# A change to a kernel

A Trainium2 kernel in raw Bass. Each change is traced through the code before it is run; then its result is given, and at the end why.

## The inputs

From the reference program:

~~~python
D_MODEL = 2048
BATCH = 1
SEQ = 256
DEPTH = 2
CHUNK = 64
N_MIXERS = 2
N_A = (DEPTH + N_MIXERS - 1) // N_MIXERS
N_B = DEPTH // N_MIXERS
NORM_EPS = 1e-6
SGU_BLOCK = 128
SGU_WIDTH = 2 * D_MODEL
SGU_GROUPS = 16
SGU_GROUP_DIM = SGU_WIDTH // SGU_GROUPS
MLA_HEADS = 16
Q_LORA_RANK = 448
KV_LORA_RANK = 512
QK_NOPE_DIM = 128
QK_ROPE_DIM = 64
V_HEAD_DIM = 128
MLA_WIDTH = MLA_HEADS * V_HEAD_DIM
ROPE_THETA = 10000.0
Q_BLOCK = 128
N_MIXERS_2 = 3
HEAD_DIM = 64
ROPE_DIM = HEAD_DIM // 4
ROPE_THETA_2 = 500000.0
NORM_EPS_2 = 1e-5
A_HEADS = D_MODEL // HEAD_DIM
A_KV_HEADS = A_HEADS // 8
A_GROUP = A_HEADS // A_KV_HEADS
A_WIDTH = A_HEADS * HEAD_DIM
A_KV_WIDTH = A_KV_HEADS * HEAD_DIM
A_IN = 2 * A_WIDTH + 2 * A_KV_WIDTH
A_WINDOW = 128
A_QBLOCK = 128
B_HEADS = D_MODEL // HEAD_DIM
B_KV_GROUPS = 4
B_GROUP = B_HEADS // B_KV_GROUPS
B_WIDTH = B_HEADS * HEAD_DIM
B_KV_WIDTH = B_KV_GROUPS * HEAD_DIM
B_N_BRANCH = 3
CMP_BLOCK = 32
CMP_STRIDE = 16
SLC_BLOCK = 64
def setup_inputs(seed=0):
    out = dict(first_inputs(seed))
    for name, value in second_inputs(seed + 1).items():
        if name != "x":
            out[name + "_2"] = value
    return out
def setup_inputs(seed=0):
    import zlib
    import numpy as np
    out = dict(_drawn_inputs(seed))
    spreads = {}
    factors = {'ada_b': 2.928,
     'sgu_norm_g': 5.804,
     'sgu_b_s': 4.799,
     'mla_q_norm_g': 8.0,
     'mla_kv_norm_g': 3.65,
     'norm_w_2': 8.0,
     'final_norm_w_2': 7.806,
     'a_sinks_2': 4.903,
     'b_cmp_k_pos_2': 8.0,
     'b_cmp_v_pos_2': 16.032}
    for name, (base, spread) in spreads.items():
        noise = np.random.default_rng([zlib.crc32(name.encode()), seed]).standard_normal(out[name].shape)
        drawn = base * np.exp(spread * noise) if base else spread * noise
        out[name] = __import__('jax').numpy.asarray(drawn.astype(out[name].dtype))
    for name, factor in factors.items():
        out[name] = (out[name] * factor).astype(out[name].dtype)
    return out
~~~

## The kernel

This version passes the check below. Parts that the changes do not touch are left out, as marked.

~~~python
from contextlib import ExitStack
import numpy as np
import concourse.bass as bass
from concourse import mybir
from concourse.alu_op_type import AluOpType as ALU
F32 = mybir.dt.float32
F32R = mybir.dt.float32r
I32 = mybir.dt.int32
ACT = mybir.ActivationFunctionType
AX = mybir.AxisListType.X
ds = bass.ds
P = 128
S = 256
TB = S // P
D = 2048
KT = D // P
NB = 512
# ... lines 18 to 24 stand in the diff
SGU_W = 2 * D
SGU_G = 16
# ... lines 27 to 32 left out
QL_P = QL // 4
HPP = 2
HD = 64
NKV = 4
# ... lines 37 to 40 left out
NCMP = (S - 32) // 16 + 1
CL, CS, CH = 32, 16, 256
ADA_C = 512
ADA_N = D // ADA_C
NEG = -1e30
# ... lines 46 to 60 left out
def shape_constants():
    q, k = np.arange(P)[:, None], np.arange(P)[None, :]
    f = np.float32
    add = lambda ok: np.where(ok, 0.0, NEG).astype(f)
    zero = np.zeros((P, P), f)
    chunk = add(k // 64 <= q // 64)
# ... lines 67 to 73 left out
    last = np.arange(NCMP) * CS + CL - 1
# ... lines 75 to 85 left out
def build(nc, T, stages=STAGES):
    es = ExitStack()
    with es:
        def sb(name, cols, dt=F32):
            return es.enter_context(nc.sbuf_tensor(name, [P, cols], dt))
        def sem(name):
            return es.enter_context(nc.semaphore(name))
        def sb_both(name, cols):
            at = -(-nc.sbuf_base // 32) * 32
            plain = sb(name, cols)
            return plain, nc.alloc_sbuf_tensor_at(name + "_r", [P, cols], F32R, offset=at)
        reg_a, reg_a_r = sb_both("reg_a", 2 * TB * D)
        reg_b, reg_b_r = sb_both("reg_b", 2 * TB * D)
        reg_h, reg_h_r = sb_both("reg_h", 2 * KT * S)
        reg_w, reg_w_r = sb_both("reg_w", RING * CHUNK_KT * NB)
        reg_raw = sb("reg_raw", RING * SPLIT_KT * NB)
        reg_c = sb("reg_c", 10465)
        cst_sb = sb("cst_sb", CONST_N)
        vec_sb = sb("vec_sb", VEC_N)
        small = sb("small", 640)
        ps = es.enter_context(nc.psum_tensor("ps", [P, 8, NB], F32))
        x_sb = reg_a[:, 0:TB * D].rearrange("p (t n) -> p t n", t=TB)
        y_sb = reg_a[:, TB * D:].rearrange("p (t n) -> p t n", t=TB)
        v_sb = reg_a[:, :].rearrange("p (t n) -> p t n", t=TB)
        x_sgu = reg_h[:, 0:TB * D].rearrange("p (t n) -> p t n", t=TB)
# ... lines 111 to 117 stand in the diff
        oT_mix = (kts(reg_b_r[:, 0:KT * S]), hT_lo)
        z_sb = reg_b[:, KT * S:].rearrange("p (t n) -> p t n", t=TB)
        ring = reg_w[:, :].rearrange("p (r k n) -> p r k n", r=RING, k=CHUNK_KT)
        raw_ring = reg_raw[:, :].rearrange("p (r k n) -> p r k n", r=RING, k=SPLIT_KT)
        split_ring = reg_w_r[:, :].rearrange("p (r e k n) -> p r e k n", r=RING, e=2, k=SPLIT_KT)
        ada0_buf = reg_b[:, :].rearrange("p (j n) -> p j n", j=4)
        ada_buf = reg_c[:, 0:4 * ADA_C].rearrange("p (j n) -> p j n", j=4)
        ada_acc = reg_c[:, 2048:6144]
        gate_g = sb("gate_g", D)
        def cst(name, lo=0, n=None):
            at, w = CONST_AT[name]
            return cst_sb[:, at + lo:at + lo + (w - lo if n is None else n)]
        def vec(name, lo=0, n=None):
            at, w = VEC_AT[name]
            return vec_sb[:, at + lo:at + lo + (w - lo if n is None else n)]
# ... lines 133 to 207 left out
        hidT = [ap.rearrange("p (k n) -> p k n", k=2)
                for ap in (cols(reg_c, 10240, 120), sb("hidden_v", 120)[:, :])]
        k_dup = [tn(cols(reg_c, 5120 + m * 1024, 1024)) for m in range(2)]
# ... lines 211 to 217 stand in the diff
        red = sm(TB * RD)
# ... lines 219 to 234 left out
        w_full = [sem(f"w_full{s}") for s in range(RING)]
        raw_full = [sem(f"raw_full{s}") for s in range(RING)]
        hi_done = sem("hi_done")
# ... lines 238 to 244 stand in the diff
        ada_full = [sem(f"ada_full{j}") for j in range(4)]
# ... lines 246 to 248 left out
        cols_done = sem("cols_done")
# ... lines 250 to 259 stand in the diff
        ms_done = sem("ms_done")
# ... lines 261 to 263 left out
        xT_free = [sem("xT_free0"), sem("xT_free1")]
# ... lines 265 to 272 left out
        y_done = sem("y_done")
# ... lines 274 to 280 stand in the diff
        cT_act = sem("cT_act")
# ... lines 282 to 304 left out
        class Mixer:
            def __init__(self, name, branches):
# ... lines 307 to 317 left out
                self.scores = sem(f"{name}_scores")
# ... lines 319 to 342 left out
        cmp_pv = sem("cmp_pv")
# ... lines 344 to 364 stand in the diff
            n_chunks = blocks * chunks
# ... lines 366 to 374 left out
        def block_done(name, b):
            return (b + 1) * chunks_per[name] + chunk_base[name]
        def filled(c_base, c):
            return 16 * (c_base // RING + c // RING + 1)
        def filled_at(c_base, c, j):
            if isinstance(c, int):
                return filled(c_base, c + j)
# ... lines 382 to 387 stand in the diff
            sp.dma_start(cst_sb[:, :], T["consts"]).then_inc(consts_in, 16)
            sp.dma_start(vec_sb[:, :], T["vecs"]).then_inc(consts_in, 16)
            sp.dma_start(x_sb, T["x"][0].rearrange("(t p) n -> p t n", p=P)).then_inc(x_in, 16)
            def chunk(c, src, rows=P, slot=None, dst=None):
                sp.wait_ge(w_used, c - RING + 1)
                if dst is None:
                    dst = ring[0:rows, slot, :, 0:src.shape[-1]]
                    src = src.rearrange("(k p) n -> p k n", p=rows)
                sp.dma_start(dst, src).then_inc(w_full[slot], 16)
            def raw_chunk(name, c, src, slot, first=False):
                if not first:
                    sp.wait_ge(lo_done, c + (split_base[name] - RING + 1))
                sp.dma_start(raw_ring[:, slot, :, 0:src.shape[-1]], src.rearrange("(k p) n -> p k n", p=P)
                             ).then_inc(raw_full[slot], 16)
            def stream(name, n0, n1, w, col0, cpb=SCPB, width=NB):
                def body(n):
                    for j in range(cpb):
                        raw_chunk(name, cpb * n + j, w[j * 256:(j + 1) * 256, ds(col0 + n * NB, width)], j % RING)
                if n1 - n0 == 1:
                    body(n0)
# ... lines 408 to 422 stand in the diff
            def ada0_tile(t, us, first=False):
                for u in us:
                    for m in range(2):
                        q = 2 * u + m
                        if not first:
                            sp.wait_ge(ada0_used, 4 * t + q - 3)
# ... lines 429 to 433 left out
            sp.dma_start(pos_i[:, :], T["pos"]).then_inc(pos_in, 16)
            sp.dma_start(sinks, T["a_sinks_2"][0:1, :].to_broadcast([P, NKV * HG])).then_inc(sinks_in, 16)
# ... lines 436 to 438 left out
            def uz_block(n):
                if not (isinstance(n, int) and n == 0):
                    sp.wait_ge(mix_done, n)
                sp.dma_start(w_cur, T["w_s"][:, ds(n * GPB * P, GPB * P)].rearrange("p (g n) -> p g n", g=GPB)
                             ).then_inc(wcur_in, 16)
                for part in range(2):
                    if part:
                        if not (isinstance(n, int) and n == 0):
                            sp.wait_ge(y_done, n)
# ... lines 448 to 456 left out
            if stages >= 2:
                stream("mla_in", 0, 6, T["mla_w_in"][0], 0)
                with sp.Fori(0, 4) as i:
                    for u in range(2):
                        pair = 2 * i + u
                        chunk(chunk_base["mla_heads"] + 2 * pair, T["mla_w_uq"][0][:, ds(pair * HPP * QKD, HPP * QKD)],
                              rows=QL_P, slot=2 * u)
                        chunk(chunk_base["mla_heads"] + 2 * pair + 1,
                              T["mla_w_ukv"][0][:, ds(pair * NB, NB)], slot=2 * u + 1)
                stream("mla_out", 0, 4, T["mla_w_out"][0], 0)
# ... lines 467 to 494 stand in the diff
            for tb in range(TB):
                if stages == 5:
                    sp.wait_ge(out_ready, tb + 1)
                sp.dma_start(T["out"][0][tb * P:(tb + 1) * P, :], (x_sb if stages < 5 else y_sb)[:, tb, :]
                             ).then_inc(out_in, 16)
            sp.wait_ge(out_in, 16 * TB)
        ADA_STAGES = ((0, 2 * D, 1), (1, 0, 0), (1, D, 1), (1, 2 * D, 0))
        @block.gpsimd
        def _(pool):
# ... lines 504 to 514 left out
            def init_acc(half, layer, col):
# ... lines 516 to 519 left out
                pool.dma_start(acc[0:1, :], T["ada_b"][layer:layer + 1, col:col + D]).then_inc(acc_init, 16)
            init_acc(0, 0, 0)
            init_acc(1, 0, D)
            pool.dma_start(gate_g[:, :], T["post_g"][0:1, :].to_broadcast([P, D])).then_inc(postg_in, 16)
# ... lines 524 to 534 left out
            pool.wait_ge(w_used, block_done("sgu_uz", 15))
            pool.dma_start(x_sgu, T["x"][0].rearrange("(t p) n -> p t n", p=P)).then_inc(x_back, 16)
# ... lines 537 to 542 stand in the diff
                               ).then_inc(gain_in, 16)
        N_NORMS = min(stages + 1, 5)
        @block.tensor
# ... lines 546 to 581 stand in the diff
            yT_parts = (parts((yT_hi, yT_hi))[0],
                        lambda k, tb: yT_lo[:, k // 4, k % 4 // 2, k % 2, tb * P:(tb + 1) * P])
            def norm_transpose(idx, kp):
                n = idx * KT // 2 + kp
                if n >= 2:
                    pe.wait_ge(xT_free[kp % 2], n // 2)
                for k in range(2):
                    for tb in range(TB):
                        f = (2 * kp + k) * P
                        mm = pe.matmul(ps[:, 6 + kp % 2, k * S + tb * P:k * S + (tb + 1) * P],
                                       x_sb[:, tb, f:f + P], diag[:, tb, :], start=True, stop=True)
                mm.then_inc(xT_done, 1)
# ... lines 594 to 618 left out
            for bank in range(2):
                pe.wait_ge(xT_free[bank], KT // 4)
# ... lines 621 to 662 left out
            if stages >= 2:
# ... lines 664 to 775 left out
                with pe.Fori(0, 3) as i:
                    for par in range(2):
                        heads(i, par)
                heads(3, 0)
                heads(3, 1, last=True)
                def out_blocks(name, pair):
                    lhs = parts(pair)
                    pe.wait_ge(proj_free, block_base[name])
                    with pe.Fori(0, 2) as i:
                        for u in range(2):
                            pe.wait_ge(proj_free, block_base[name] + 2 * i + max(u - 1, 0))
                            gemm_split(*lhs, 2 * u, name, 2 * SCPB * i + SCPB * u)
                pe.wait_ge(ogc_done, CREDIT["ogc_done"] + 8)
                out_blocks("mla_out", oT_mla)
            def kvz(m):
                name = m.name
                if m.branches == 1:
                    gemm_split(*hT_parts, 0, "a_kvz", 0, norm=2)
                    z_name, z_at = "a_kvz", 1
                else:
                    b0 = block_base["b_kv"]
                    for b in range(4):
                        if b >= 2:
                            pe.wait_ge(proj_free, b0 + b - 1)
                        gemm_split(*hT_parts, 2 * (b % 2), "b_kv", SCPB * b, width=NB if b < 3 else 96,
                                   norm=None if b else 3)
                    z_name, z_at = "b_z", 0
# ... lines 803 to 819 left out
                if m.branches == 2:
                    for c in range(2):
                        if c:
                            pe.wait_ge(c_copied, 1)
                        for g in range(NKV):
                            for tb in range(TB):
                                at = (g % 2) * S + tb * P
                                lo = (c * NKV + g) * P
# ... lines 828 to 830 left out
            def compress_w1(c):
                pe.wait_ge(unfolded, c + 1)
                if c:
                    pe.wait_ge(c_copied, 2)
# ... lines 835 to 841 stand in the diff
                                       start=(k == 0), stop=(k == CL // 2 - 1))
                    if k % 4 == 3:
                        mm.then_inc(w1_used, 1)
            def compress_w2(c):
                pe.wait_ge(gelu_done, c + 1)
# ... lines 847 to 858 left out
            def groups(m):
                name, NU = m.name + "_q", m.units
                b0 = block_base[name]
                is_b = m.branches == 2
                def rows(h):
                    return slice((h % 2) * HD, (h % 2 + 1) * HD)
                def scores(g, u):
# ... lines 866 to 871 left out
                    mm.then_inc(m.scores, 1)
# ... lines 873 to 879 left out
                def pv(g, u):
                    h, br = u % HG, u // HG
                    pe.wait_ge(m.ptc_dve if u % 2 else m.ptc_act, (NU // 2) * g + u // 2 + 2)
                    if h == 0:
                        pe.wait_ge(m.o_read, m.reads * (g + 1) + br + is_b)
                    src = raw[br + is_b]
                    v = lambda tb: src[:, tb, ds(NKV * HD + g * HD, HD)]
                    pt = probT2[u % 2]
                    pe.matmul(ps[:, 6, h * HD:(h + 1) * HD], pt[:, 0:P], v(0), start=True, stop=True)
# ... lines 889 to 909 stand in the diff
                    for bank in range(2):
                        pe.wait_ge((m.ptc_act, m.ptc_dve)[bank], (NU // 2) * g + 1)
                        pe.wait_ge(m.ogc_done, g + 1)
                        for j in range(2):
                            for tb in range(TB):
                                pair = 2 * bank + j
# ... lines 916 to 958 left out
                    for bank in range(2):
                        for j in range(2):
                            for tb in range(TB):
                                pair = 2 * bank + j
                                mm = pe.transpose(ps[:, 4 + bank, j * S + tb * P:j * S + (tb + 1) * P],
# ... lines 964 to 974 stand in the diff
                    compress_w2(1)
# ... lines 976 to 981 left out
                pe.wait_ge(m.ogc_done, NKV + 1)
            for m, idx in ((ma, 2), (mb, 3)):
                if m is not None:
                    norm_start(idx)
                    pe.wait_ge(proj_free, block_base["a_kvz" if idx == 2 else "b_kv"])
                    kvz(m)
                    if idx == 3:
                        compress_w1(0)
                    groups(m)
                    out_blocks(f"{m.name}_out", oT_mix)
        @block.scalar
        def _(act):
            act_n = [0]
            def norm_stats(idx):
# ... lines 996 to 1014 left out
            def split_chunk(name, c, j):
                g, slot = chunk_base[name], j % RING
                act.wait_ge(raw_full[slot], filled_at(split_base[name], c, j))
                if not (isinstance(c, int) and g + c + j < RING):
                    act.wait_ge(w_used, c + (g + j - RING + 1))
                act.activation(split_ring[:, slot, 0], raw_ring[:, slot], ACT.Copy).then_inc(hi_done, 1)
            def splits(name, c, n=SCPB, more=True, start=LEAD):
                for j in range(start, LEAD + n if more else n):
                    split_chunk(name, c, j)
# ... lines 1024 to 1045 left out
            def v_blocks(i, first=False):
                for u in range(2):
                    splits("sgu_v", 2 * SCPB * i + SCPB * u, start=HT_NEXT if first and not u else LEAD)
                    act.wait_ge(w_used, block_done("sgu_v", 2 * i + u))
# ... lines 1050 to 1171 left out
            def kvz(m):
                if m.branches == 1:
                    splits("a_kvz", 0, start=HT_NEXT)
                    act.wait_ge(w_used, block_done("a_kvz", 0))
                    act.activation(raw[0], ps[:, 0:2, :], ACT.Copy).then_inc(proj_free, 1)
                    z_name, z_at = "a_kvz", 1
                else:
                    for b in range(3):
                        splits("b_kv", SCPB * b, start=LEAD if b else HT_NEXT)
                        act.wait_ge(w_used, block_done("b_kv", b))
# ... lines 1182 to 1188 left out
                    splits("b_kv", 3 * SCPB)
                    act.wait_ge(w_used, block_done("b_kv", 3))
# ... lines 1191 to 1197 stand in the diff
                                   ).then_inc(proj_free, 1)
# ... lines 1199 to 1204 left out
                if m.branches == 2:
                    for c in range(2):
                        act.wait_ge(c_turned, c + 1)
                        for bank in range(2):
                            a = act.activation(kcT[c][:, 2 * bank:2 * bank + 2, :],
                                               ps[:, 6 + bank, :].rearrange("p (g s) -> p g s", g=2), ACT.Copy)
# ... lines 1211 to 1220 stand in the diff
                def q_copy(g):
                    act.wait_ge(w_used, block_done(name, g))
                    act.activation(q_grp, ps[:, 0:2, :], ACT.Copy).then_inc(proj_free, 1)
                def exps(g, u):
                    h, br = u % HG, u // HG
                    act.wait_ge(m.max_done, 2 + NU * g + u + 1)
                    for tb in range(TB):
                        n = tb * HG + h
                        blk = prob4[u % 4][:, tb * P:tb * P + (tb + 1) * P]
# ... lines 1230 to 1236 stand in the diff
                    if is_b:
                        act.wait_ge(cmp_shifted, g + 1)
                        act.activation(p_cmp, p_cmp, ACT.Exp, scale=SCALE2).then_inc(cmp_exp, 1)
# ... lines 1240 to 1245 stand in the diff
                                       ACT.Copy).then_inc(cmp_copied, 1)
                    for u in range(NU):
                        if u % 2 == 0:
                            act.wait_ge(m.pt_done, 4 + NU * g + u + 1)
                            act.wait_ge(m.pv_done, NU * g + u + 1)
                            act.activation(probT2[0], ps[:, 4, 0:SCW], ACT.Copy).then_inc(m.ptc_act, 1)
                        if u == NU - 2 and not last:
# ... lines 1253 to 1258 stand in the diff
                    act.wait_ge(m.ogt_done, 2 * g + 1)
                    for bank in range(2):
                        if bank:
                            act.wait_ge(m.ogt_done, 2 * g + 2)
                        act.activation(oT_mix[0][:, ds(4 * g + 2 * bank, 2), :],
# ... lines 1264 to 1274 stand in the diff
                    hT_copies(idx, ("a_kvz", "b_kv")[idx - 2])
# ... lines 1276 to 1283 stand in the diff
                        splits(name, SCPB * b, more=b < 3 or more_after.get(name, False))
                        if stages > idx + 1:
# ... lines 1286 to 1289 left out
        def _(dve):
# ... lines 1291 to 1302 left out
            def norm_x(idx, eps, final=False):
                dve.wait_ge(ssq_done, idx + 1)
                link(dve.tensor_reduce(rms[:, 0:TB], xsq.rearrange("p (t b) -> p t b", t=TB), AX, ALU.add))
                dve.tensor_scalar(rms[:, 0:TB], rms[:, 0:TB], 1.0 / D, eps, ALU.mult, ALU.add).then_inc(ms_done, 1)
# ... lines 1307 to 1317 left out
            def split_chunk(name, c, j):
                slot = j % RING
                dve.wait_ge(hi_done, c + (split_base[name] + j + 1))
                dve.tensor_tensor(split_ring[:, slot, 1], raw_ring[:, slot], split_ring[:, slot, 0].bitcast(F32),
                                  ALU.subtract).then_inc(lo_done, 1)
            def splits(name, c, n=SCPB, more=True, between=(), start=LEAD):
                between = list(between)
                todo = range(start, LEAD + n if more else n)
                for i, j in enumerate(todo):
                    split_chunk(name, c, j)
                    for _ in range(-(-len(between) // (len(todo) - i))):
                        between.pop(0)()
            def hT_copies(idx, name):
                for kp in range(KT // 2):
                    dve.wait_ge(hT_up, idx * KT // 2 + kp + 1)
                    pair = slice(2 * kp, 2 * kp + 2)
# ... lines 1334 to 1391 left out
            def v_blocks(i, first=False):
                for u in range(2):
                    t = 4 * i + 2 * u
                    splits("sgu_v", 2 * SCPB * i + SCPB * u, start=HT_NEXT if first and not u else LEAD,
                           between=ada_gemv(0, t) + ada_gemv(0, t + 1))
# ... lines 1397 to 1475 left out
            def copy_blocks(name, y):
                n = chunks_per[name]
                for b in range(4):
                    splits(name, n * b, n, more=b < 3 or more_after[name],
                           between=[f for t in range(4) for f in ada_gemv(3, 4 * b + t)] if name == "sgu_out" else ())
# ... lines 1481 to 1508 left out
            if stages >= 2:
# ... lines 1510 to 1567 left out
                def heads(i, par, last=False):
# ... lines 1569 to 1571 left out
                    for h in range(HPP):
# ... lines 1573 to 1575 left out
                        for tb in range(TB):
                            lo, hi = tb * P, tb * P + (tb + 1) * P
# ... lines 1578 to 1625 left out
            def rotation_angles():
                two_pi = 2 * np.pi
                parts, rest = [], two_pi
# ... lines 1629 to 1648 left out
                dve.tensor_scalar(turns, turns, -1.0, float(np.pi / 2), ALU.mult, ALU.add).then_inc(trig_in, 1)
# ... lines 1650 to 1663 left out
            def kvz(m):
                def keys(br):
                    src = raw[br + (m.branches == 2)]
                    dve.wait_ge(proj_free, block_base["a_kvz" if m.branches == 1 else "b_kv"] + br + m.branches)
# ... lines 1668 to 1673 left out
                z_name, z_at = ("a_kvz", 1) if m.branches == 1 else ("b_z", 0)
# ... lines 1675 to 1684 left out
                for b in range(2):
                    splits(z_name, SCPB * (b + z_at))
                for br in range(m.branches):
                    dve.wait_ge(m.k_turned, br + 1)
# ... lines 1689 to 1702 stand in the diff
                for a in range(2):
                    for e in range(2):
                        half, k = slice(e * HD, (e + 1) * HD), slice(a * CS // 2, (a + 1) * CS // 2)
# ... lines 1706 to 1710 left out
            def compressed():
# ... lines 1712 to 1714 left out
                dve.tensor_copy(vcmp[0:NCMP, :], ps[0:NCMP, 5, 0:NKV * HD]).then_inc(cmp_kv, 1)
                dve.wait_ge(cmp_kv, 1)
                link(dve.memset(kcmp_grp, 0.0))
            def groups(m):
                name, NU = m.name + "_q", m.units
                is_b = m.branches == 2
# ... lines 1721 to 1730 left out
                def softmax(g, u, step):
                    h = u % HG
                    dve.wait_ge(m.scores, 1 + NU * g + u + 1)
                    dve.wait_ge(m.pt_done, NU * g + u + 1)
                    take_waits()
                    for tb in range(TB):
                        n = tb * HG + h
                        lo, hi = tb * P, tb * P + (tb + 1) * P
# ... lines 1739 to 1744 left out
                def finish(g, read, step):
# ... lines 1746 to 1766 left out
                    if is_b and read:
                        step(dve.tensor_tensor(o_grp, o_grp, o_tmp, ALU.add))
                    if read == m.reads - 1:
                        dve.tensor_tensor(o_grp, o_grp, z_sb[:, :, ds(g * HW, HW)], ALU.mult).then_inc(m.og_done, 1)
# ... lines 1771 to 1779 stand in the diff
                    if is_b:
                        for e in range(2):
                            half = slice(e * HD, (e + 1) * HD)
# ... lines 1783 to 1791 left out
                    if is_b:
# ... lines 1793 to 1801 left out
                        dve.tensor_tensor(pc, pc, cm.rearrange("p (t h n) -> p t h n", t=TB, n=1)
                                          .to_broadcast([P, TB, HG, NCMP]), ALU.subtract).then_inc(cmp_shifted, 1)
# ... lines 1804 to 1810 left out
                    if is_b:
                        dve.wait_ge(cmp_exp, g + 1)
# ... lines 1813 to 1818 stand in the diff
                            dve.wait_ge(m.pv_done, NU * g + u + 1)
                            dve.tensor_copy(probT2[1], ps[:, 5, 0:SCW]).then_inc(m.ptc_dve, 1)
                        if u + 2 < NU:
# ... lines 1822 to 1827 stand in the diff
                                          .to_broadcast([P, TB, HG]), ALU.add).then_inc(m.sink_in, 1)
# ... lines 1829 to 1834 stand in the diff
                        v = dve.tensor_tensor(oT_mix[1][:, k, :], ps[:, 4 + bank, :].rearrange("p (j s) -> p j s", j=2),
                                              oT_mix[0][:, k, :].bitcast(F32), ALU.subtract)
                    v.then_inc(m.ogc_done, 1)
                    while k_at[0] < GROUP_STEPS:
                        k_at[0] += 1
                        dve.sem_inc(dve_step, 1)
# ... lines 1841 to 1854 stand in the diff
                name = f"{m.name}_out"
                for b in range(4):
                    splits(name, SCPB * b, more=b < 3 or more_after.get(name, False))
                    dve.wait_ge(w_used, block_done(name, b))
# ... lines 1859 to 1875 left out
def kernel(**inputs):
# ... lines 1877 to 1881 left out
    def columns(v, rows=P):
# ... lines 1883 to 1896 left out
    T = {n: nc.dram_tensor(n, v.shape, mybir.dt.from_np(v.dtype), kind="ExternalInput").ap()
         for n, v in arrays.items()}
    T["out"] = nc.dram_tensor("out", (1, S, D), F32, kind="ExternalOutput").ap()
# ... lines 1900 to 1902 left out
~~~

## The check

Each version is built for the chip and then run in the instruction-level simulator with its race detector on. The run must end, and the outputs must be finite and agree with the reference within bounds. A version can fail by a data race, a semaphore race, a deadlock, NaN or inf, wrong values, a read of memory that it has not written, or a refusal by the build. The simulator fills memory that was never written with NaN and refuses most reads of bytes that still belong to an earlier tile.

## Change 1, to the kernel above

~~~diff
--- before.py
+++ after.py
@@ -18,7 +18,6 @@
 CHUNK_KT = 4
 SPLIT_KT = 2
 RING = 4
-CPB = KT // CHUNK_KT
 SCPB = KT // SPLIT_KT
 LEAD = RING - 1
 HT_NEXT = KT // 2 + 1
@@ -111,7 +110,7 @@
         y_sgu = reg_h[:, TB * D:].rearrange("p (t n) -> p t n", t=TB)
         kts = lambda ap: ap.rearrange("p (k s) -> p k s", s=S)
         hT_hi, hT_lo = kts(reg_h_r[:, 0:KT * S]), kts(reg_h_r[:, KT * S:])
-        hT_lo_f, hT = kts(reg_h[:, KT * S:]), kts(reg_h[:, 0:KT * S])
+        hT_lo_f = kts(reg_h[:, KT * S:])
         yT_hi = kts(reg_b_r[:, :])
         yT_lo = reg_a_r[:, :].rearrange("p (a n j s) -> p n a j s", a=2, j=2, s=S)
         oT_mla = (hT_hi, hT_lo)
@@ -211,7 +210,7 @@
         kcT = [cols(r_, lo, 1024).rearrange("p (g s) -> p g s", g=NKV) for r_, lo in ((reg_c, 7168), (scr, 768))]
         unfold = [cols(reg_c, 8192 + m * 960, 960).rearrange("p (k g n) -> p k g n", k=CL // 2, g=NKV) for m in range(2)]
         kc_dup = tn(gate_g[:, :])
-        w1_ring = reg_raw[:, :].rearrange("p (r k n) -> p r k n", r=RING, k=4)
+        w1_ring = reg_b[:, 0:4096].rearrange("p (r k n) -> p r k n", r=RING, k=4)
         pos_i = es.enter_context(nc.sbuf_tensor("pos_i", [P, TB], I32))
         pos_f = sm(TB)
         ang = sm(TB * RD)
@@ -238,7 +237,6 @@
         lo_done = sem("lo_done")
         w_used = sem("w_used")
         hT_up = sem("hT_up")
-        hT_whole = sem("hT_whole")
         ada0_full = [sem(f"ada0_full{j}") for j in range(4)]
         ada0_used = sem("ada0_used")
         proj_free = sem("proj_free")
@@ -250,10 +248,8 @@
         aff_ready = sem("aff_ready")
         gate_rows = sem("gate_rows")
         gate_read = sem("gate_read")
-        gate_ready = sem("gate_ready")
         postg_in = sem("postg_in")
         dve_step = sem("dve_step")
-        act_step = sem("act_step")
         x_blk = sem("x_blk")
         out_ready = sem("out_ready")
         ssq_done = sem("ssq_done")
@@ -274,7 +270,6 @@
         yt_done = sem("yt_done")
         yT_up = sem("yT_up")
         yT_done = sem("yT_done")
-        craw_done = sem("craw_done")
         c_ssq = sem("c_ssq")
         c_normed = sem("c_normed")
         cT_turned = sem("cT_turned")
@@ -344,21 +339,19 @@
         c_turned = sem("c_turned")
         c_copied = sem("c_copied")
         unfolded = sem("unfolded")
-        w1_full = [sem(f"w1_full{j}") for j in range(RING)]
+        w1_full = [[sem(f"w1{c}_full{j}") for j in range(RING)] for c in "kv"]
         w1_used = sem("w1_used")
-        hid_done = sem("hid_done")
         gelu_done = sem("gelu_done")
         cmp_w2 = sem("cmp_w2")
         cmp_kv = sem("cmp_kv")
-        gates_done = sem("gates_done")
         ysq_done = sem("ysq_done")
         chunk_base, block_base, chunks_per, split_base, whole_base = {}, {}, {}, {}, {}
         c_at = b_at = s_at = 0
         for name, blocks, chunks, split in (
                 ("sgu_v", 8, SCPB, 1), ("sgu_uz", 16, SCPB, 1), ("sgu_out", 4, 2 * SCPB, 1),
                 ("mla_in", 6, SCPB, 1), ("mla_heads", 16, 1, 0), ("mla_out", 4, SCPB, 1),
-                ("a_kvz", 5, SCPB, 1), ("a_q", 4, CPB, 0), ("a_out", 4, SCPB, 1),
-                ("b_kv", 4, SCPB, 1), ("b_z", 4, SCPB, 1), ("b_q", 4, CPB, 0),
+                ("a_kvz", 5, SCPB, 1), ("a_q", 4, SCPB, 1), ("a_out", 4, SCPB, 1),
+                ("b_kv", 4, SCPB, 1), ("b_z", 4, SCPB, 1), ("b_q", 4, SCPB, 1),
                 ("b_out", 4, SCPB, 1)):
             chunk_base[name], block_base[name], chunks_per[name], split_base[name] = c_at, b_at, chunks, s_at
             whole_base[name] = c_at - s_at
@@ -382,6 +375,15 @@
             return c * 4 + (16 * (c_base // RING + j // RING + 1))
         CREDIT = {"ptc_act": 1, "ptc_dve": 1, "ogc_done": 1, "og_done": 1, "ada_used": ADA_N, "pt_done": 2, "pv_done": 1,
                   "ogt_done": 1}
+        SPLIT_AT = {1: {"start": (0,), "scores": (1,), 0: (2,), 1: (3,), 2: (4,), 4: (5,), "tail": (6, 7)},
+                    2: {"start": (0,), "scores": (1,), 0: (2,), 4: (3,), 8: (4,), 12: (5,), "tail": (6, 7)}}
+        def group_splits(m, g, split_chunk, last, tail_too):
+            def split_at(where):
+                if last or (where == "tail" and not tail_too):
+                    return
+                for i in SPLIT_AT[m.branches].get(where, ()):
+                    split_chunk(f"{m.name}_q", SCPB * (g + 1), 2 + LEAD + i)
+            return split_at
         block = es.enter_context(nc.Block())
         @block.sync
         def _(sp):
@@ -408,15 +410,6 @@
                 else:
                     with sp.Fori(n0, n1) as i:
                         body(i)
-            def stream_whole(name, w, between=None):
-                def body(n):
-                    for j in range(CPB):
-                        chunk(chunk_base[name] + CPB * n + j, w[j * 512:(j + 1) * 512, ds(n * NB, NB)], slot=j)
-                body(0)
-                if between is not None:
-                    between()
-                with sp.Fori(1, 4) as n:
-                    body(n)
             w_in = T["sgu_w_in"][0]
             for j in range(RING):
                 raw_chunk("sgu_v", j, w_in[j * 256:(j + 1) * 256, SGU_W:SGU_W + NB], j, first=True)
@@ -467,28 +460,22 @@
             if stages >= 3:
                 w = T["a_w_in_2"][0]
                 stream("a_kvz", 0, 5, w, D)
-                stream_whole("a_q", w)
+                stream("a_q", 0, 4, w, 0)
                 stream("a_out", 0, 4, T["a_w_out_2"][0], 0)
             if stages >= 4:
                 w = T["b_w_in_2"][0]
                 stream("b_kv", 0, 3, w, D)
                 stream("b_kv", 3, 4, w, D, width=96)
+                sp.wait_ge(w_used, chunk_base["b_kv"])
+                for j in range(RING):
+                    sp.dma_start(w1_ring[:, j], T["b_cmp_k_w1_2"][0][j * 512:(j + 1) * 512, :]
+                                 .rearrange("(k p) n -> p k n", p=P)).then_inc(w1_full[0][j], 16)
                 stream("b_z", 0, 4, w, D + 6 * NKV * HD + 96)
                 w2 = T["b_cmp_k_w2_2"][0].rearrange("(k p) n -> p k n", p=P)
                 for m in range(2):
                     sp.dma_start(w2k[:, :, m * HD:(m + 1) * HD], w2).then_inc(w2_in, 16)
                 sp.dma_start(w2v, T["b_cmp_v_w2_2"][0].rearrange("(k p) n -> p k n", p=P)).then_inc(w2_in, 16)
-                def w1(m, name):
-                    for j in range(RING):
-                        if m:
-                            sp.wait_ge(w1_used, j + 1)
-                        else:
-                            sp.wait_ge(lo_done, split_base["b_out"] - RING + 1 + j)
-                        sp.dma_start(w1_ring[:, j], T[name][0][j * 512:(j + 1) * 512, :]
-                                     .rearrange("(k p) n -> p k n", p=P)).then_inc(w1_full[j], 16)
-                w1(0, "b_cmp_k_w1_2")
-                stream_whole("b_q", w, between=lambda: w1(1, "b_cmp_v_w1_2"))
-                sp.wait_ge(w1_used, 2 * RING)
+                stream("b_q", 0, 4, w, 0)
                 stream("b_out", 0, 4, T["b_w_out_2"][0], 0)
             if stages < 5:
                 sp.wait_ge(*x_final(stages, 3))
@@ -537,6 +524,11 @@
             if stages >= 2:
                 pool.wait_ge(proj_free, block_base["sgu_out"] + 4)
                 pool.dma_start(gate_g[:, :], T["post_g"][1:2, :].to_broadcast([P, D])).then_inc(postg_in, 16)
+            if stages >= 4:
+                for j in range(RING):
+                    pool.wait_ge(w1_used, j + 1)
+                    pool.dma_start(w1_ring[:, j], T["b_cmp_v_w1_2"][0][j * 512:(j + 1) * 512, :]
+                                   .rearrange("(k p) n -> p k n", p=P)).then_inc(w1_full[1][j], 16)
             if stages >= 5:
                 pool.wait_ge(w_used, block_done("b_q", NKV - 1))
                 pool.dma_start(last_gain, T["final_norm_w_2"].rearrange("(a n) -> a n", a=1).to_broadcast([P, D])
@@ -546,36 +538,25 @@
         def _(pe):
             pe.wait_ge(consts_in, 32)
             pe.wait_ge(ones_set, 1)
-            def gemm_k(k, lhs, bank, c_base, c, n_k, width=NB, rows=P):
-                j = k // CHUNK_KT
-                slot = (c_base + c + j) % RING if isinstance(c, int) else j % RING
-                if k % CHUNK_KT == 0:
-                    pe.wait_ge(w_full[slot], filled_at(c_base, c, j))
+            def gemm_k(k, hi, lo, bank, name, c, n_k=KT, width=NB, norm=None):
+                j = k // SPLIT_KT
+                if k % SPLIT_KT == 0:
+                    pe.wait_ge(lo_done, c + (split_base[name] + j + 1))
+                    if norm is not None:
+                        pe.wait_ge(xT_free[j % 2], norm * KT // 4 + j // 2 + 1)
+                w_hi, w_lo = (split_ring[:, j % RING, e, k % SPLIT_KT, 0:width] for e in range(2))
                 for tb in range(TB):
-                    mm = pe.matmul(ps[:, bank + tb, 0:width], lhs[0:rows, k, tb * P:(tb + 1) * P],
-                                   ring[0:rows, slot, k % CHUNK_KT, 0:width], start=(k == 0), stop=(k == n_k - 1))
-                if k % CHUNK_KT == CHUNK_KT - 1:
+                    out = ps[:, bank + tb, 0:width]
+                    pe.matmul(out, hi(k, tb), w_hi, start=(k == 0), stop=False)
+                    pe.matmul(out, hi(k, tb), w_lo, start=False, stop=False)
+                    mm = pe.matmul(out, lo(k, tb), w_hi, start=False, stop=(k == n_k - 1))
+                if k % SPLIT_KT == SPLIT_KT - 1:
                     mm.then_inc(w_used, 1)
-            def gemm(lhs, bank, c_base, c, n_k=KT, width=NB, rows=P):
-                for k in range(n_k):
-                    gemm_k(k, lhs, bank, c_base, c, n_k, width, rows)
+                    if norm is not None and j + 2 < KT // 2:
+                        norm_transpose(norm, j + 2)
             def gemm_split(hi, lo, bank, name, c, n_k=KT, width=NB, norm=None):
                 for k in range(n_k):
-                    j = k // SPLIT_KT
-                    if k % SPLIT_KT == 0:
-                        pe.wait_ge(lo_done, c + (split_base[name] + j + 1))
-                        if norm is not None:
-                            pe.wait_ge(xT_free[j % 2], norm * KT // 4 + j // 2 + 1)
-                    w_hi, w_lo = (split_ring[:, j % RING, e, k % SPLIT_KT, 0:width] for e in range(2))
-                    for tb in range(TB):
-                        out = ps[:, bank + tb, 0:width]
-                        pe.matmul(out, hi(k, tb), w_hi, start=(k == 0), stop=False)
-                        pe.matmul(out, hi(k, tb), w_lo, start=False, stop=False)
-                        mm = pe.matmul(out, lo(k, tb), w_hi, start=False, stop=(k == n_k - 1))
-                    if k % SPLIT_KT == SPLIT_KT - 1:
-                        mm.then_inc(w_used, 1)
-                        if norm is not None and j + 2 < KT // 2:
-                            norm_transpose(norm, j + 2)
+                    gemm_k(k, hi, lo, bank, name, c, n_k, width, norm)
             def parts(pair):
                 return [lambda k, tb, t=t: t[:, k, tb * P:(tb + 1) * P] for t in pair]
             hT_parts = parts((hT_hi, hT_lo))
@@ -835,7 +816,7 @@
                 for k in range(CL // 2):
                     j = k // 4
                     if k % 4 == 0:
-                        pe.wait_ge(w1_full[j], 16 * (c + 1))
+                        pe.wait_ge(w1_full[c][j], 16)
                     for hh in range(2):
                         mm = pe.matmul(ps[:, 4 + 2 * c + hh, 0:NKV * NCMP], w1_ring[:, j, k % 4, hh * P:(hh + 1) * P],
                                        unfold[c][:, k, :, :].rearrange("p g n -> p (g n)"),
@@ -889,21 +870,21 @@
                     pe.matmul(ps[:, 7, h * HD:(h + 1) * HD], pt[:, P:2 * P], v(0), start=True, stop=False)
                     pe.matmul(ps[:, 7, h * HD:(h + 1) * HD], pt[:, 2 * P:3 * P], v(1),
                               start=False, stop=True).then_inc(m.pv_done, 1)
-                tail = 4 if is_b else 3
+                tail = 4
                 fill = {"start": 2, "turned": 1, "scores": 1}
-                fill.update({u: 1 for u in range(0, 14, 2)} if is_b else {0: 2, 1: 2, 2: 2, 3: 2, 4: 1})
+                fill.update({u: 1 for u in range(0, 14, 2)} if is_b else {0: 2, 1: 2, 2: 2, 3: 1, 4: 1})
                 if is_b:
                     fill["cmp"] = 1
                 assert tail + sum(fill.values()) == KT
                 def first_queries(g):
                     pe.wait_ge(proj_free, b0 + g)
                     for k in range(tail):
-                        gemm_k(k, hT, 0, whole_base[name], CPB * g, KT)
+                        gemm_k(k, *hT_parts, 0, name, SCPB * g)
                 def group(g, last=False, tail_too=True):
                     k_next = [tail]
                     def next_queries(where):
                         for _ in range(0 if last else fill.get(where, 0)):
-                            gemm_k(k_next[0], hT, 0, whole_base[name], CPB * (g + 1), KT)
+                            gemm_k(k_next[0], *hT_parts, 0, name, SCPB * (g + 1))
                             k_next[0] += 1
                     next_queries("start")
                     pe.wait_ge(m.q_roped, g + 1)
@@ -964,11 +945,9 @@
                                                   o_grp[:, tb, pair * P:(pair + 1) * P], ident)
                         mm.then_inc(m.ogt_done, 1)
                 pe.wait_ge(proj_free, b0)
-                for q in range(4):
-                    pe.wait_ge(hT_whole, 4 * (1 + is_b) - 3 + q)
-                    for k in range(4 * q, 4 * q + 4):
-                        gemm_k(k, hT, 0, whole_base[name], 0, KT)
-                    if is_b and q == 1:
+                for k in range(KT):
+                    gemm_k(k, *hT_parts, 0, name, 0)
+                    if is_b and k == KT // 2 - 1:
                         compress_w1(1)
                         compress_w2(0)
                 if is_b:
@@ -1191,7 +1170,7 @@
                     act.activation(gates, ps[:, 2:4, 0:96], ACT.Sigmoid).then_inc(proj_free, 1)
                     z_name, z_at = "b_z", 0
                 def z_block(b):
-                    splits(z_name, SCPB * (b + z_at), more=b < 3)
+                    splits(z_name, SCPB * (b + z_at))
                     act.wait_ge(w_used, block_done(z_name, b + z_at))
                     bank = 2 * ((b + z_at) % 2)
                     act.activation(z_sb[:, :, b * NB:(b + 1) * NB], ps[:, bank:bank + 2, :], ACT.Silu
@@ -1211,10 +1190,10 @@
                         a.then_inc(c_copied, 1)
                 z_block(2)
                 z_block(3)
-            def compress():
-                for c in range(2):
-                    act.wait_ge(w1_used, (c + 1) * RING)
-                    act.activation(hidT[c], ps[:, 4 + 2 * c:6 + 2 * c, 0:NKV * NCMP], ACT.Gelu_apprx_tanh).then_inc(gelu_done, 1)
+            def gelu(c):
+                act.wait_ge(w1_used, (c + 1) * RING)
+                act.activation(hidT[c], ps[:, 4 + 2 * c:6 + 2 * c, 0:NKV * NCMP], ACT.Gelu_apprx_tanh
+                               ).then_inc(gelu_done, 1)
             def groups(m):
                 name, NU = m.name + "_q", m.units
                 is_b = m.branches == 2
@@ -1230,7 +1209,9 @@
                         a = act.activation(blk, blk, ACT.Exp, bias=nmx2[:, n:n + 1],
                                            accum_out=sums2[br][:, n:n + 1])
                     a.then_inc(m.exp_done, 1)
-                def group(g, last=False):
+                def group(g, last=False, tail_too=True):
+                    split_at = group_splits(m, g, split_chunk, last, tail_too)
+                    split_at("start")
                     act.wait_ge(m.turned, 2 * g + 1)
                     act.activation(qT_grp[:, 0:2, :], ps[:, 4, :].rearrange("p (j s) -> p j s", j=2), ACT.Copy
                                    ).then_inc(m.qT_act, 1)
@@ -1240,6 +1221,7 @@
                     act.wait_ge(m.og_done, g + 1)
                     exps(g, 0)
                     exps(g, 1)
+                    split_at("scores")
                     if is_b:
                         act.wait_ge(cmp_turned, g + 1)
                         act.activation(pT_cmp[0:HG * NCMP], ps[0:HG * NCMP, 7, 0:S].rearrange("p (t n) -> p t n", t=TB),
@@ -1253,6 +1235,8 @@
                             q_copy(g + 1)
                         if u + 2 < NU:
                             exps(g, u + 2)
+                        split_at(u)
+                    split_at("tail")
                     if not is_b:
                         act.wait_ge(m.sink_in, g + 1)
                         act.activation(sink_e, sink_e, ACT.Exp).then_inc(m.sink_exp, 1)
@@ -1264,11 +1248,18 @@
                                        ps[:, 4 + bank, :].rearrange("p (j s) -> p j s", j=2), ACT.Copy
                                        ).then_inc(m.ogc_up, 1)
                 act.sem_inc(m.ptc_act, 1)
+                if is_b:
+                    gelu(0)
+                for j in range(LEAD, SCPB + LEAD):
+                    if is_b and j == LEAD + SCPB // 2:
+                        gelu(1)
+                    split_chunk(name, 0, j)
                 q_copy(0)
-                with act.Fori(0, NKV - 1) as g:
+                for j in range(SCPB + LEAD, SCPB + LEAD + 2):
+                    split_chunk(name, 0, j)
+                with act.Fori(0, NKV - 2) as g:
                     group(g)
-                for j in range(LEAD):
-                    split_chunk(f"{m.name}_out", 0, j)
+                group(NKV - 2, tail_too=False)
                 group(NKV - 1, last=True)
             for m, idx in ((ma, 2), (mb, 3)):
                 if m is not None:
@@ -1276,8 +1267,6 @@
                     if idx == 2:
                         rotation_angles()
                     kvz(m)
-                    if idx == 3:
-                        compress()
                     groups(m)
                     name = f"{m.name}_out"
                     for b in range(4):
@@ -1689,14 +1678,9 @@
                     dve.tensor_copy(kT_all[br][:, 2:4, :], ps[:, 5, :].rearrange("p (g s) -> p g s", g=2)
                                     ).then_inc(m.kT_dve, 1)
                 for b in range(2, 4):
-                    splits(z_name, SCPB * (b + z_at), more=b < 3)
+                    splits(z_name, SCPB * (b + z_at))
                     if m.branches == 2:
                         unfold_blocks(b - 2)
-                dve.wait_ge(w_used, block_done(z_name, 3 + z_at))
-                for q in range(4):
-                    k = slice(4 * q, 4 * q + 4)
-                    dve.tensor_tensor(hT[:, k, :], hT_hi[:, k, :].bitcast(F32), hT_lo[:, k, :].bitcast(F32), ALU.add
-                                      ).then_inc(hT_whole, 1)
             def unfold_blocks(c):
                 pos = vec(("pos_k", "pos_v")[c])
                 dve.wait_ge(c_copied, c + 1)
@@ -1771,9 +1755,11 @@
                 def rope_q(g, after):
                     dve.wait_ge(proj_free, b0 + g + 1)
                     rotate(q_grp, HG, after).then_inc(m.q_roped, 1)
-                def group(g, last=False):
+                def group(g, last=False, tail_too=True):
                     k_at[0] = 0
                     step = mark(g)
+                    split_at = group_splits(m, g, split_chunk, last, tail_too)
+                    split_at("start")
                     dve.wait_ge(m.scores, NU * g + 1)
                     for br in range(m.branches):
                         v = dve.tensor_copy(kT_grp[br].rearrange("p (g s) -> p g s", g=1), kT_all[br][:, ds(g, 1), :])
@@ -1813,6 +1799,7 @@
                         step(dve.tensor_reduce(cm, p_cmp.rearrange("p (m n) -> p m n", n=NCMP), AX, ALU.add))
                         step(dve.tensor_scalar(cm, cm, 1e-30, None, ALU.max))
                         finish(g, 0, step)
+                    split_at("scores")
                     for u in range(NU):
                         if u % 2:
                             dve.wait_ge(m.pt_done, 4 + NU * g + u + 1)
@@ -1822,6 +1809,7 @@
                             softmax(g, u + 2, step)
                         if is_b and u == HG:
                             finish(g, 1, step)
+                        split_at(u)
                     if not is_b:
                         dve.wait_ge(m.max_done, 2 + NU * (g + 1))
                         dve.tensor_tensor(t8(sink_e), t8(nmx2), sink_grp.rearrange("p (t h) -> p t h", t=1)
@@ -1829,6 +1817,7 @@
                     if not last:
                         rope_q(g + 1, step)
                     finish(g, m.reads - 1, step)
+                    split_at("tail")
                     for bank in range(2):
                         dve.wait_ge(m.ogc_up, 2 * g + bank + 1)
                         k = ds(4 * g + 2 * bank, 2)
@@ -1841,14 +1830,16 @@
                 for what, n in ((m.max_done, 2), (m.pt_done, 4), (m.pv_done, 2), (m.ptc_dve, 1), (m.scores, 1),
                                 (m.ogc_done, 1), (m.o_read, m.reads), (m.og_done, 1)):
                     dve.sem_inc(what, n)
+                splits(name, 0)
                 rope_q(0, None)
                 if is_b:
                     compressed()
+                for j in range(SCPB + LEAD, SCPB + LEAD + 2):
+                    split_chunk(name, 0, j)
                 base[0] = steps[0]
-                with dve.Fori(0, NKV - 1) as g:
+                with dve.Fori(0, NKV - 2) as g:
                     group(g)
-                for j in range(LEAD):
-                    split_chunk(f"{m.name}_out", 0, j)
+                group(NKV - 2, tail_too=False)
                 group(NKV - 1, last=True)
                 steps[0] += GROUP_STEPS * NKV
             def residual(m):
~~~

### Trace

1. The diff, in order.
- CPB and the `hT` view (reg_h[:, 0:4096]) go.
- `w1_ring` moves from reg_raw to reg_b[:, 0:4096].
- Semaphores `hT_whole` and several others go; `w1_full` becomes two lists of RING.
- `a_q` and `b_q` become split streams of 8 chunks; `SPLIT_AT` and `group_splits` are new.
- SP: `stream_whole` goes, the k w1 load moves ahead of `b_z`, and the v w1 load moves to the Pool queue.
- PE: `gemm_k` becomes the three-matmul form with hi and lo; the queries use `*hT_parts`; `tail` is 4 and `fill` changes; the first query block loops without `hT_whole`.
- ACT: `gelu(c)` and split chunks are placed inside `groups`; the last loop trips are peeled.
- DVE: the hi+lo sum into `hT` goes; split chunks are placed inside `groups`.

2. Constants and fill. SCPB = 16/2 = 8. Mixer a has 4 + (2+1+1) + (2+2+2+1+1) = 16. Mixer b has 4 + 4 + 7 + 1 = 16. Both meet the assert.

3. Does the k w1 DMA overwrite live bytes? reg_b[:, 0:4096] is also `oT_mix[0]`, read by the a_out matmuls. SP waits `w_used >= chunk_base["b_kv"]`, which counts every a_out chunk. `z_sb` begins at column 4096. The v load waits `w1_used >= j + 1`, the end of PE's use of slot j. ACT writes `oT_mix[0]` in mixer b only after `gelu(1)` has waited `w1_used >= 8`. This closes.

4. `w1_full`: each semaphore now gets one DMA of 16 and PE waits 16. One incrementer each, so no shared count.

5. Do the splits starve? Before the loop ACT splits q chunks 3..10 and, after `q_copy(0)`, 11 and 12. Chunk 12 waits for chunk 8 to be used, which is `first_queries(1)`, k = 0,1, released by `q_copy(0)`. In group 0, mixer a, the splits are 13 at start (needs chunk 9, k 2,3 of the tail), 14 at scores (needs 10, k 4,5 at "start"), 15 at u=0 (needs 11, "turned" and "scores"), 16 at u=1 (needs 12, fill at 0), 17 at u=2 (needs 13), 18 at u=4 (needs 14), and 19, 20 at the tail (need 15, 16). Chunk 16 is in `first_queries(2)`, whose placing is left out, but it follows the q copy. Group 2 gives chunks 29..34, so a_out starts with its LEAD of 3. Counts agree.

6. `gelu(1)` on ACT stands before split chunk 7. PE calls `compress_w1(1)` after k = 7, having used only chunks 0..3. `gelu(0)` waits for w1_used 4 from `compress_w1(0)`, ahead of the groups. No cycle appears.

7. Who owns hT_lo while the groups run? The printed line is `oT_mix = (kts(reg_b_r[:, 0:KT * S]), hT_lo)`. DVE ends each group with `dve.tensor_tensor(oT_mix[1][:, k, :], ...)`, `k = ds(4 * g + 2 * bank, 2)`. So group 0 writes hT_lo k 0..3, group 1 writes 4..7, group 2 writes 8..11. Before the change the queries read `hT`, the sum held in the hi half, so hT_lo was free. Now `gemm_k(k, *hT_parts, ...)` issues `pe.matmul(out, lo(k, tb), w_hi, ...)`, where lo is hT_lo.

8. The trips. Group 0: PE reads k 4..15 for q1 and k 0..3 for q2. No transposes or `ogt_done` increments are followed by anything in the printed end of the group, so the q2 reads fall before them. DVE waits `ogc_up`, ACT waits `ogt_done`, so group 0's write is after those reads. Group 1: PE reads k 4..15 for q2, still intact, then k 0..3 for q3, which group 0 has already replaced with the attention output's lo. Group 2: PE reads k 4..15 for q3, of which 4..7 belong to group 1's output. The contents are wrong for q3 on any schedule, though both are small residuals, so the size of the error is not certain to pass the bound.

9. Is the group 2 read ordered with group 1's write? `next_queries("start")` is the first act of the group and runs k = 4, 5. Its wait is `lo_done` for q chunk 24 + 2 = 26. In group 1 DVE splits chunks 16 + 5 + i: i = 5, at u = 4, is chunk 26, and even i = 6, 7 ("tail") stand before the `oT_mix[1]` writes. So that wait passes before those writes. The wait `pe.wait_ge(m.ogc_done, g + 1)`, which with one credit means group g-1's copies are over, comes later, after `q_roped`. `q_roped` is also later, and `rope_q(g + 1, step)` precedes the writes on DVE anyway.

10. From the other side, DVE writes k 4,5 after `ogc_up` 3, which depends on the transposes of group 1, not on PE's group 2 matmuls. PE can go straight from its last transpose to the k = 4 matmul while ACT copies bank 4 and DVE subtracts into hT_lo k 4,5. The Trainium skill's overview says engines run in parallel and unsynced access to the same memory is a hazard. Neither direction is ordered. Part of PE's group body is left out, but no printed line after the transposes waits for the write.

11. Weighing. Spaces, w1 and split counts close. The shared hT_lo does not: the unordered PE read against the DVE write in mixer a, group 2, should be met by the race detector before any output comparison. The stale contents in q3 are a second, later fault, possibly within bounds. The forecast is a data race on reg_h's upper half.

Verdict before the run: it fails with a data race (chance of passing: 4 in 100).

### Result

The version failed with a data race.

~~~text
RaceCondition: Single-core race (core 0)
WRITE(reg_h_r_51) without proper synchronization with prior op READ(reg_h_r_51) which is PE instruction #5693, but this WRITE is only synchronized with PE instructions through #5686.
Prior Instruction I-5232 :  PE Matmult out=[dt.float32@ps_set:[[4096, 128], [1, 512]]] in=[dt.float32r@reg_w_r_52_set+4096:[[8192, 128], [1, 512]], dt.float32r@reg_h_r_51_set+5120:[[8192, 128], [1, 128]]] start_tensor_calc=False stop_tensor_calc=False tile_size=(128, 128) tile_position=(0, 0) 
Current Instruction I-13211 : DVE TensorTensor out=[dt.float32r@reg_h_r_51_set:R[DVE_tmp_13224][[8192, 128], [1, 512]]] in=[dt.float32@ps_set+2048:[[4096, 128], [1, 512]], dt.float32@reg_b_r_50_set:R[DVE_tmp_13218][[8192, 128], [1, 512]]] op=AluOpType.subtract 
~~~

## Trying a fix

Steps 9 and 10 found it. The read at reg_h_r+5120 is lo(4, 0) in PE #5693; the DVE subtract I-13211 writes `oT_mix[1]` there, synchronised only through #5686. The output residual needs storage apart from hT_lo; each group's consumed z_sb strips fit its four tiles.

~~~diff
--- before.py
+++ after.py
@@ -115,5 +115,5 @@
         yT_lo = reg_a_r[:, :].rearrange("p (a n j s) -> p n a j s", a=2, j=2, s=S)
         oT_mla = (hT_hi, hT_lo)
-        oT_mix = (kts(reg_b_r[:, 0:KT * S]), hT_lo)
+        oT_mix = (kts(reg_b_r[:, 0:KT * S]), kts(reg_b_r[:, KT * S:]))
         z_sb = reg_b[:, KT * S:].rearrange("p (t n) -> p t n", t=TB)
         ring = reg_w[:, :].rearrange("p (r k n) -> p r k n", r=RING, k=CHUNK_KT)
@@ -762,4 +762,6 @@
                 def out_blocks(name, pair):
                     lhs = parts(pair)
+                    if pair is oT_mix:
+                        lhs[1] = lambda k, tb: oT_mix[1][:, 8 * (k % 4 // 2) + 2 * (k // 4) + k % 2, tb * P:(tb + 1) * P]
                     pe.wait_ge(proj_free, block_base[name])
                     with pe.Fori(0, 2) as i:
@@ -1822,5 +1824,6 @@
                         dve.wait_ge(m.ogc_up, 2 * g + bank + 1)
                         k = ds(4 * g + 2 * bank, 2)
-                        v = dve.tensor_tensor(oT_mix[1][:, k, :], ps[:, 4 + bank, :].rearrange("p (j s) -> p j s", j=2),
+                        v = dve.tensor_tensor(oT_mix[1][:, ds(2 * g + 8 * bank, 2), :],
+                                              ps[:, 4 + bank, :].rearrange("p (j s) -> p j s", j=2),
                                               oT_mix[0][:, k, :].bitcast(F32), ALU.subtract)
                     v.then_inc(m.ogc_done, 1)
~~~

Bank b of group g writes 512 columns at 2048b + 512g in z_sb, exactly a strip whose gate values that group has multiplied in. hT_lo stays intact for every query, curing the stale q3 operand too. The output matmuls use the same permutation, and no space or semaphore count is added. The risks are a left-out scratch user of z_sb's half and a fault in mixer b not yet reached. Chance of passing: 77 in 100.

The patched version passed the check.

The run confirms that the patched version passes in the simulator; it was not run on a chip. The patch cures the fault: the group writes of `oT_mix[1]` and the query reads of `hT_lo` no longer share bytes, and no wait is added. The printed change is kept whole. Its one cost is that `z_sb` no longer keeps a group's gate values afterwards. The pass exposed no conflicting scratch user in the left-out lines.

## Why change 1 failed

The deciding rule, that accesses by two engines to the same memory, at least one of them a write, need an ordering, rests on the Trainium skill's overview, which calls unsynced concurrent access to the same memory a real hazard; on a chip what this matmul reads would depend on timing.

Before the change no wait was needed here: the queries read `hT`, the hi half, and the output residual took the half that they had left free.

The trace in hindsight. The forecast was right. Step 10 decided it, naming the pair of accesses, and step 9 correctly ruled out the `lo_done`, `ogc_done` and `q_roped` waits.

Step 8 rested on left-out lines for where `first_queries` stands in the group, and step 10 on the unprinted part of PE's body; the message settles the latter. The second fault of step 8 needs no race for k 0..3, which group 0 has replaced before q3 reads them; what k 4 and 5 hold when q3 reads them depends on the race. Its size against the bound was not run. The patched version does not have it, since no group writes `hT_lo` any more.

To carry over. When a change makes matmuls read a buffer half that was free before, list every write through its other names (here `oT_mix[1]` is `hT_lo`) and check each against reads prefetched for later groups, including those right after the transposes.
